# A change to a kernel

A Trainium2 kernel in raw Bass. Each change is traced through the code before it is run; then its result is given, and at the end why.

## The inputs

From the reference program:

~~~python
D_MODEL = 2048
BATCH = 1
SEQ = 512
DEPTH = 1
N_HEADS_A = 8
HEAD_DIM_A = 128
D_A = N_HEADS_A * HEAD_DIM_A
MOBA_BLOCK = 256
MOBA_TOPK = 3
Q_CHUNK = 32
N_BUCKETS = 32
MAX_DISTANCE = 128
N_HEADS_B = 8
QK_DIM_B = 128
V_DIM_B = 128
D_B_QK = N_HEADS_B * QK_DIM_B
D_B = N_HEADS_B * V_DIM_B
RET_CHUNK = 128
ROT_BASE = 10000.0
D_PLE = 256
EPS = 1e-6
SPLIT_SIZES = (D_A, D_A, D_A, D_A, D_B_QK, D_B_QK, D_B, D_B, D_MODEL, D_MODEL)
D_IN = sum(SPLIT_SIZES)
kernel_name = 'hybrid_moba_retention_gated_block'
_drawn_inputs = setup_inputs
def setup_inputs(seed: int = 0) -> dict:
    key = jax.random.key(seed)
    ks = jax.random.split(key, 13)
    f32 = jnp.float32
    nrm = lambda k, shape, s: jax.random.normal(k, shape, f32) * s
    return {
        'x': nrm(ks[0], (BATCH, SEQ, D_MODEL), 1.0),
        'p': nrm(ks[1], (DEPTH, BATCH, SEQ, D_PLE), 1.0),
        'g_mix': 1.0 + nrm(ks[2], (DEPTH, D_MODEL), 0.02),
        'w_in': nrm(ks[3], (DEPTH, D_MODEL, D_IN), D_MODEL ** -0.5),
        'w_a': nrm(ks[4], (DEPTH, D_A, D_MODEL), D_A ** -0.5),
        'w_b': nrm(ks[5], (DEPTH, D_B, D_MODEL), D_B ** -0.5),
        'w_out': nrm(ks[6], (DEPTH, D_MODEL, D_MODEL), D_MODEL ** -0.5),
        'g_ple': 1.0 + nrm(ks[7], (DEPTH, D_MODEL), 0.02),
        'w_ple_gate': nrm(ks[8], (DEPTH, D_MODEL, D_MODEL), D_MODEL ** -0.5),
        'w_ple_proj': nrm(ks[9], (DEPTH, D_PLE, D_MODEL), D_PLE ** -0.5),
        'rel_bias': nrm(ks[10], (N_BUCKETS, N_HEADS_A), 0.5),
        'g_final': 1.0 + nrm(ks[11], (D_MODEL,), 0.02),
    }
def setup_inputs(seed=0):
    import zlib
    import numpy as np
    out = dict(_drawn_inputs(seed))
    spreads = {}
    factors = {'g_mix': 4.705, 'g_ple': 8.0, 'rel_bias': 3.112, 'g_final': 2.905}
    for name, (base, spread) in spreads.items():
        noise = np.random.default_rng([zlib.crc32(name.encode()), seed]).standard_normal(out[name].shape)
        drawn = base * np.exp(spread * noise) if base else spread * noise
        out[name] = __import__('jax').numpy.asarray(drawn.astype(out[name].dtype))
    for name, factor in factors.items():
        out[name] = (out[name] * factor).astype(out[name].dtype)
    return out
~~~

## The kernel

This version passes the check below. Parts that the changes do not touch are left out, as marked.

~~~python
from contextlib import ExitStack
import numpy as np
import concourse.bass as bass
from concourse import mybir
P = 128
S, D = 512, 2048
NH, DH = 8, 128
D_A = NH * DH
D_PLE = 256
EPS = 1e-6
BUCKETS, MAX_DISTANCE = 32, 128
BLOCK = 256
ROT_BASE = 10000.0
CH = 512
KT = D // P
KY = D_A // P
TT = S // P
NC_ = D // CH
RAW = 8
SPLIT = 4
LEAD = SPLIT - 1
GATES = 4 * D_A * 2
REV = 640
MASK = -1.0e30
BIG = 1.0e38
KP = D_PLE // P
HEAD0 = NC_ * KP
MERGE0 = HEAD0 + 2 * NH * KT
MERGE_STEPS = 2 * (KT + KY)
# ... lines 30 to 32 left out
STEPS = LAST0 + 2 * KT
F32, F32R = mybir.dt.float32, mybir.dt.float32r
ACT = mybir.ActivationFunctionType
ALU = mybir.AluOpType
AX = mybir.AxisListType
COPY = ACT.Copy
# ... lines 39 to 59 left out
def hybrid_block(nc, x, p, g_mix, w_in, w_a, w_b, w_out, g_ple, w_ple_gate, w_ple_proj, rel_bias,
                 g_final, c_onehot, c_mask, c_cos, c_sin, c_decay, c_ident, out):
    x2d = x.rearrange("b s d -> (b s) d")
    p2d = p.rearrange("l b s d -> (l b s) d")
    out2d = out.rearrange("b s d -> (b s) d")
# ... lines 65 to 70 left out
    bias_row = nc.dram_tensor("bias_row", [NH, REV], F32)
    bias_rep = nc.dram_tensor("bias_rep", [NH * P * REV + REV], F32)
    ple_kept = nc.dram_tensor("ple_kept", [S, D], F32)
    top = [(nc.sbuf_base + 31) // 32 * 32]
    def at(name, shape, dt, offset):
        return nc.alloc_sbuf_tensor_at(name, shape, dt, offset=offset)
    def place(name, shape, dt=F32):
        offset = top[0]
        top[0] += (4 * int(np.prod(shape[1:])) + 31) // 32 * 32
        assert top[0] <= nc.sbuf_usable_end, (name, top[0])
        return at(name, shape, dt, offset), offset
    hT_hi, hT_at = place("hT_hi", [P, KT, S], F32R)
    hT_lo, _ = place("hT_lo", [P, KT, S], F32R)
    yT_hi, yT_at = place("yT_hi", [P, KT, S], F32R)
    yT_lo, _ = place("yT_lo", [P, KT, S], F32R)
    raw, _ = place("raw", [P, RAW, CH])
    w_hi, _ = place("w_hi", [P, SPLIT, CH], F32R)
    w_lo, _ = place("w_lo", [P, SPLIT, CH], F32R)
    pT_hi, _ = place("pT_hi", [P, 2, S], F32R)
    pT_lo, _ = place("pT_lo", [P, 2, S], F32R)
    ident, _ = place("ident", [P, P])
    ones, _ = place("ones", [P, P])
    gmix_col, _ = place("gmix_col", [P, KT])
    gple_col, _ = place("gple_col", [P, KT])
    eps_col, _ = place("eps_col", [P, 1])
    sq_x, _ = place("sq_x", [P, TT])
    rms_x, _ = place("rms_x", [P, TT])
    inv_x, _ = place("inv_x", [P, TT])
    sq1, _ = place("sq1", [P, TT, NC_])
    sum1, _ = place("sum1", [P, TT])
    rms1, _ = place("rms1", [P, TT])
    inv1, _ = place("inv1", [P, TT])
    half1, _ = place("half1", [P, TT])
    sq2, _ = place("sq2", [P, TT, NC_])
    sum2, _ = place("sum2", [P, TT])
    rms2, _ = place("rms2", [P, TT])
    inv2, _ = place("inv2", [P, TT])
    warm, _ = place("warm", [P, 2])
    k_sum, _ = place("k_sum", [P, 1])
    k_mean, _ = place("k_mean", [P, 1])
    finite, _ = place("finite", [P, 2])
    cap, _ = place("cap", [P, 2])
    neg_max, _ = place("neg_max", [P, TT])
    row_sum, _ = place("row_sum", [P, TT])
    row_inv, _ = place("row_inv", [P, TT])
    region = top[0]
    KIB = 1024
    assert region + 52 * KIB <= nc.sbuf_usable_end
    x_nat = at("x_nat", [P, TT, D], F32, region)
    p_nat = at("p_nat", [P, TT, D_PLE], F32, yT_at)
# ... lines 121 to 143 left out
    sin_sb = at("sin_sb", [P, S], F32, region + 50 * KIB)
    rot_cos = at("rot_cos", [P, S], F32, region + 16 * KIB)
    rot_sin = at("rot_sin", [P, S], F32, region + 18 * KIB)
    o_rms = at("o_rms", [P, S], F32, region + 20 * KIB)
    probs_hi = at("probs_hi", [P, 10 * P], F32R, region + 22 * KIB)
    probs_lo = at("probs_lo", [P, 10 * P], F32R, region + 27 * KIB)
    o_sq = at("o_sq", [P, S], F32, region + 32 * KIB)
    sq_junk = at("sq_junk", [P, D], F32, yT_at + 16 * KIB)
    ple_out = at("ple_out", [P, TT, D], F32, yT_at + 32 * KIB)
    merged = at("merged", [P, KT, S], F32, region)
    g_tanh = at("g_tanh", [P, 4, S], F32, region + 32 * KIB)
    x_res = at("x_res", [P, TT, D], F32, region)
    junk = at("junk", [P, CH], F32, region + 32 * KIB)
    pg_tanh = at("pg_tanh", [P, TT, CH], F32, region + 32 * KIB)
    ple = at("ple", [P, TT, D], F32, hT_at)
    gfin = at("gfin", [P, D], F32, hT_at + 32 * KIB)
    junk2 = at("junk2", [P, CH], F32, hT_at + 40 * KIB)
    with ExitStack() as ctx:
        bank = [ctx.enter_context(nc.psum_tensor(f"bank{i}", [P, CH], F32)) for i in range(8)]
        def sem(name):
            return ctx.enter_context(nc.semaphore(name))
        ident_landed, p_landed, x_landed = sem("ident_landed"), sem("p_landed"), [sem(f"x_landed{t}") for t in range(TT)]
        small_landed, rel_landed = sem("small_landed"), sem("rel_landed")
        sq_done, rms_done, inv_done, scaled = sem("sq_done"), sem("rms_done"), sem("inv_done"), sem("scaled")
        ones_set = sem("ones_set")
        bias_mm, bias_added, bias_stored, bias_spread = sem("bias_mm"), sem("bias_added"), sem("bias_stored"), sem("bias_spread")
        p_turned, p_hi, p_lo = sem("p_turned"), sem("p_hi"), sem("p_lo")
        x_turned, h_hi, h_lo = sem("x_turned"), sem("h_hi"), sem("h_lo")
# ... lines 172 to 181 left out
        biased, max_ready, exp_done = sem("biased"), sem("max_ready"), sem("exp_done")
        inv_ready, probs_ready = sem("inv_ready"), sem("probs_ready")
        p_turn, pT_hi_ready, pT_lo_ready = sem("p_turn"), sem("pT_hi_ready"), sem("pT_lo_ready")
        zs_ready, table_landed, rot_landed = sem("zs_ready"), sem("table_landed"), sem("rot_landed")
        rot_cos_done, rot_sin_done, rotated = sem("rot_cos_done"), sem("rot_sin_done"), sem("rotated")
        pv_done, osq_ready, mean_done, root_ready = sem("pv_done"), sem("osq_ready"), sem("mean_done"), sem("root_ready")
        oinv_ready, gated, y_ready, y_hi, y_lo = sem("oinv_ready"), sem("gated"), sem("y_ready"), sem("y_hi"), sem("y_lo")
        merged_ready, tanh_ready = sem("merged_ready"), sem("tanh_ready")
        m_hi, m_lo = sem("m_hi"), sem("m_lo")
        xres_landed, x1_sq = sem("xres_landed"), sem("x1_sq")
        ple_stored, ple_landed = sem("ple_stored"), sem("ple_landed")
        x1_turned, hp_hi, hp_lo = sem("x1_turned"), sem("hp_hi"), sem("hp_lo")
        sum1_ready, rms1_ready, inv1_ready, half1_ready = sem("sum1_ready"), sem("rms1_ready"), sem("inv1_ready"), sem("half1_ready")
# ... lines 195 to 197 left out
        out_ready, last_ready, out_stored = sem("out_ready"), sem("last_ready"), sem("out_stored")
        block = ctx.enter_context(nc.Block())
        def wait_sums(eng, j, group, last_step):
            if j < 3:
                eng.wait_ge(acc_done, group * 3 + (j + 1))
            else:
                eng.wait_ge(step_done, last_step + 1)
        def wait_last_sums(eng, t):
            if t % 2 == 0:
                eng.wait_ge(acc_done, 3 * (G_GATE + NC_ - 1) + t // 2 + 1)
            else:
                eng.wait_ge(step_done, LAST0 + (t // 2 + 1) * KT)
        G_HEAD = NC_
        G_MERGE = G_HEAD + 2 * NH
        G_OUT = G_MERGE + 4 * NC_
        G_GATE = G_OUT + NC_
        R_HEAD = NC_
        R_MERGE = R_HEAD + 2 * NH
        R_OUT = R_MERGE + 2 * NC_
        R_GATE = R_OUT + NC_
        def score_at(t):
            return P * (t * (t + 1) // 2)
        def decayed_at(t):
            return P * (t * TT - t * (t - 1) // 2)
        @block.sync
        def _(sp):
            sp.dma_start(ident[:, :], c_ident).then_inc(ident_landed, 16)
            sp.dma_start(p_nat[:, :, :], p2d.rearrange("(t p) d -> p t d", p=P)).then_inc(p_landed, 16)
            def vectors():
                with nc.allow_non_contiguous_dma(reason="two [2048] vectors, once"):
                    sp.dma_start(gmix_col[:, :], g_mix.rearrange("l (c p) -> p (l c)", p=P)).then_inc(small_landed, 16)
                    sp.dma_start(gple_col[:, :], g_ple.rearrange("l (c p) -> p (l c)", p=P)).then_inc(small_landed, 16)
                sp.dma_start(rel_sb[:, :], rel_bias).then_inc(rel_landed, 16)
                sp.dma_start(onehot[:, :], c_onehot).then_inc(rel_landed, 16)
                sp.dma_start(mask_row[:, :], c_mask).then_inc(rel_landed, 16)
            def load(step_mod, step, src, waits=True, pairs=False):
                slot = step_mod % RAW
                if waits:
                    sp.wait_ge(lo_ready, step - (RAW - 1))
                dst = raw[:, slot, :].rearrange("p (t c) -> p t c", c=src.shape[-1])
                if pairs:
                    src = src.rearrange("(c two) t n -> two c (t n)", two=2)
                    dst = raw[:, slot, :]
                sp.dma_start(dst, src).then_inc(raw_landed[slot], 16)
            def head_weights(k, family, h):
                cols = W_in[k * P:(k + 1) * P, family * 4 * D_A:(family + 1) * 4 * D_A]
                return cols.rearrange("p (t c) -> p t c", t=4)[:, :, bass.ds(h * DH, DH)]
            def weights(W, k, n):
                return W[k * P:(k + 1) * P, bass.ds(n * CH, CH)].rearrange("p (t c) -> p t c", t=1)
            for n in range(NC_):
                for k in range(KP):
                    load(KP * n + k, KP * n + k, weights(W_pp, k, n), waits=False)
            for t in range(TT):
                sp.dma_start(x_nat[:, t, :], x2d[t * P:(t + 1) * P, :]).then_inc(x_landed[t], 16)
            vectors()
            for k in range(KT):
                load(k, HEAD0 + k, head_weights(k, 0, 0))
            sp.wait_ge(bias_added, 2)
# ... lines 256 to 260 left out
            def bias_table(h):
                first = bias_rep[bass.ds(h * (P * REV) + (P - 1), P * (REV - 1))]
                return first.rearrange("(i r) -> i r", r=REV - 1)[:, 0:S]
# ... lines 264 to 313 left out
                for k in range(KT):
                    load(k, n * KT + (GATE0 + k), weights(W_pg, k, n))
            for half in range(2):
                for k in range(KT):
                    load(k, LAST0 + half * KT + k, weights(W_pg, k, NC_ - 1))
            for t in range(TT):
                own = D - CH if t < TT - 1 else D - 2 * CH
                sp.wait_ge(out_ready, t + 1)
                sp.dma_start(out2d[t * P:(t + 1) * P, 0:own], x_res[:, t, 0:own]).then_inc(out_stored, 16)
                sp.wait_ge(last_ready, t + 1 + (t == TT - 1))
                sp.dma_start(out2d[t * P:(t + 1) * P, own:], x_res[:, t, own:]).then_inc(out_stored, 16)
            sp.wait_ge(out_stored, 2 * 16 * TT)
        @block.tensor
        def _(pe):
            def passes(acc, st_hi, st_lo, mv_hi, mv_lo, first, last):
                pe.matmul(acc, st_hi, mv_hi, start=first, stop=False)
                pe.matmul(acc, st_hi, mv_lo, start=False, stop=False)
                return pe.matmul(acc, st_lo, mv_hi, start=False, stop=last)
            def parts_ready(step):
                pe.wait_ge(hi_ready, step + 1)
                pe.wait_ge(lo_ready, step + 1)
            def transposed_step(step_mod, step, accs, a_hi, a_lo, first, last, free=None):
                slot = step_mod % SPLIT
                parts_ready(step)
                for j in range(4):
                    if first and free is not None:
                        free(j)
                    hi, lo = w_hi[:, slot, j * P:(j + 1) * P], w_lo[:, slot, j * P:(j + 1) * P]
                    mm = passes(accs[j][:, :], hi, lo, a_hi, a_lo, first, last)
                    if last and j < 3:
                        mm.then_inc(acc_done, 1)
                mm.then_inc(step_done, 1)
            def natural_step(step_mod, step, accs, a_hi, a_lo, first, last, free=None, tiles=range(TT)):
                slot = step_mod % SPLIT
                parts_ready(step)
                for t in tiles:
                    if first and free is not None:
                        free(t)
                    mm = passes(accs[t][:, :], a_hi[:, t * P:(t + 1) * P], a_lo[:, t * P:(t + 1) * P],
                                w_hi[:, slot, :], w_lo[:, slot, :], first, last)
                    if last and t != tiles[-1]:
                        mm.then_inc(acc_done, 1)
                mm.then_inc(step_done, 1)
            low, high = bank[0:4], bank[4:8]
            pe.wait_ge(ident_landed, 16)
            pe.wait_ge(p_landed, 16)
            for c in range(KP):
                for t in range(TT):
                    mm = pe.transpose(bank[6 + c][:, t * P:(t + 1) * P], p_nat[:, t, c * P:(c + 1) * P], ident[:, :])
                mm.then_inc(p_turned, 1)
            for n in range(NC_):
                for k in range(KP):
                    if n == 0:
                        pe.wait_ge(p_hi, k + 1)
                        pe.wait_ge(p_lo, k + 1)
                    step = n * KP + k
                    natural_step(step, step, low, pT_hi[:, k, :], pT_lo[:, k, :], k == 0, k == KP - 1,
                                 lambda t: pe.wait_ge(bank_read[t], n) if n else None)
            pe.wait_ge(rel_landed, 48)
            for i in range(2):
                half = slice(i * REV // 2, (i + 1) * REV // 2)
                pe.matmul(bank[4 + i][0:NH, 0:REV // 2], rel_sb[:, :], onehot[:, half],
                          start=True, stop=True).then_inc(bias_mm, 1)
            def turn_x(c):
                if c >= 4:
                    pe.wait_ge(h_lo, c - 3)
                elif c < 2:
                    pe.wait_ge(bias_added, c + 1)
                for t in range(TT):
                    if c == 0:
                        pe.wait_ge(scaled, t + 1)
                    mm = pe.transpose(high[c % 4][:, t * P:(t + 1) * P], x_nat[:, t, c * P:(c + 1) * P], ident[:, :])
                mm.then_inc(x_turned, 1)
            def values_turned(J):
                pe.wait_ge(bank_read[2], J + (R_HEAD + 1))
                for t in range(TT):
                    mm = pe.transpose(high[3][:, t * P:(t + 1) * P], v_sb[:, t * P:(t + 1) * P], ident[:, :])
                mm.then_inc(v_turned, 1)
# ... lines 392 to 431 left out
            def retention(k, J):
# ... lines 433 to 435 left out
                if k == 4:
# ... lines 437 to 440 left out
                    for kt in range(TT - 1):
                        tile = slice(kt * P, (kt + 1) * P)
                        passes(high[kt][:, 0:S - kt * P], k_hi[:, tile], k_lo[:, tile],
                               q_hi[:, kt * P:], q_lo[:, kt * P:], True, True).then_inc(scores_done, 1)
                    pe.matmul(high[3][:, 0:P], k_sb[:, 3 * P:], q_sb[:, 3 * P:], start=True, stop=True
                              ).then_inc(scores_done, 1)
                if k == 9:
# ... lines 448 to 452 left out
                        a = decayed_at(kt)
                        passes(high[0][:, kt * P:], v_hi[:, kt, :], v_lo[:, kt, :],
                               probs_hi[:, a:a + S - kt * P], probs_lo[:, a:a + S - kt * P], kt == 0, False)
                    pe.matmul(high[0][:, (TT - 1) * P:], v_last[:, :], probs[:, decayed_at(TT - 1):], start=False,
                              stop=True).then_inc(pv_done, 1)
                if k == 11:
                    pe.wait_ge(osq_ready, J - NH + 1)
                    pe.matmul(high[1][:, :], ones[:, :], o_sq[:, :], start=True, stop=True).then_inc(mean_done, 1)
            def head_group(G, job):
                def free(j):
                    pe.wait_ge(bank_read[j], G + R_HEAD)
                for k in range(KT):
                    if isinstance(G, int) and G == 0:
                        pe.wait_ge(h_hi, k + 1)
                        pe.wait_ge(h_lo, k + 1)
                    transposed_step(k, G * KT + (HEAD0 + k), low, hT_hi[:, k, :], hT_lo[:, k, :], k == 0, k == KT - 1,
                                         free)
                    job(k)
# ... lines 471 to 478 left out
            def merge_group(n, base, job):
                def free_low(g):
                    return lambda j: pe.wait_ge(bank_read[j], g)
                def free_high(g, always):
                    return lambda j: pe.wait_ge(merge_read[j], g) if always else None
                for k in range(KT):
                    transposed_step(k, base + k, low, hT_hi[:, k, :], hT_lo[:, k, :], k == 0, k == KT - 1,
# ... lines 486 to 507 left out
            def turn_x1(n, i):
                for t in range(TT):
                    pe.wait_ge(bank_read[t], R_OUT + n + 1)
                if n == 0:
                    pe.wait_ge(merge_read[i], 2 * NC_)
                else:
                    pe.wait_ge(hp_lo, n * 4 + (i - 3))
                for t in range(TT):
                    mm = pe.transpose(high[i][:, t * P:(t + 1) * P],
                                      x_res[:, t, n * CH + i * P:n * CH + (i + 1) * P], ident[:, :])
                mm.then_inc(x1_turned, 1)
            def out_chunk(n, job):
                def free(t):
                    pe.wait_ge(bank_read[t], R_OUT + n)
                for k in range(KT):
                    if isinstance(n, int) and n == 0:
                        pe.wait_ge(m_hi, k + 1)
                        pe.wait_ge(m_lo, k + 1)
                    natural_step(k, n * KT + (OUT0 + k), low, hT_hi[:, k, :], hT_lo[:, k, :],
                                      k == 0, k == KT - 1, free)
                    job(k)
# ... lines 529 to 531 left out
            def gate_chunk(n):
                def free(t):
                    pe.wait_ge(bank_read[t], n + R_GATE)
                for k in range(KT):
                    if isinstance(n, int) and n == 0:
                        pe.wait_ge(hp_hi, k + 1)
                        pe.wait_ge(hp_lo, k + 1)
                    natural_step(k, n * KT + (GATE0 + k), low, yT_hi[:, k, :], yT_lo[:, k, :],
                                 k == 0, k == KT - 1, free)
                    if isinstance(n, int) and n == 0 and k in (3, 6, 9, 12):
                        turn_x1(NC_ - 1, (k - 3) // 3)
# ... lines 543 to 560 left out
        def tile_landed(eng, mod, step):
            use = step // RAW * 16 if isinstance(step, int) else (step - mod) * (16 // RAW)
            eng.wait_ge(raw_landed[mod], use + 16)
        def parts_free(eng, step):
            if not (isinstance(step, int) and step < SPLIT):
                eng.wait_ge(step_done, step - (SPLIT - 1))
        def raw_view(tile, pairs):
            return tile.rearrange("p (j c two) -> p j two c", j=4, two=2) if pairs else tile
        def split_view(tile, pairs):
            return tile.rearrange("p (j two c) -> p j two c", j=4, two=2) if pairs else tile
        @block.scalar
        def _(act):
            def split_hi(mod, step, pairs=False):
                if isinstance(step, int) and step >= STEPS:
                    return
                mod = mod % RAW
                tile_landed(act, mod, step)
                parts_free(act, step)
                act.activation(split_view(w_hi[:, mod % SPLIT, :], pairs), raw_view(raw[:, mod, :], pairs), COPY
                               ).then_inc(hi_ready, 1)
            def x_rms(t):
                act.wait_ge(x_landed[t], 16)
                act.activation(sq_junk[:, :], x_nat[:, t, :], ACT.Square, accum_out=sq_x[:, t:t + 1]).then_inc(sq_done, 1)
                act.wait_ge(sq_done, t + 1)
                act.activation(rms_x[:, t:t + 1], sq_x[:, t:t + 1], ACT.Sqrt, bias=eps_col[:, :], scale=1.0 / D
                               ).then_inc(rms_done, 1)
            for c in range(KP):
                act.wait_ge(p_turned, c + 1)
                act.activation(pT_hi[:, c, :], bank[6 + c][:, :], COPY).then_inc(p_hi, 1)
            for k in range(LEAD):
                split_hi(k, k)
            act.wait_ge(ones_set, 2)
            for n in range(NC_):
                for k in range(KP):
                    step = n * KP + k
                    split_hi(step + LEAD, step + LEAD)
                if n == 1:
                    x_rms(1)
                for t in (0, 1):
                    wait_sums(act, t, n, None)
                    act.activation(ple_out[:, t, n * CH:(n + 1) * CH], bank[t][:, :], COPY, scale=0.5
                                   ).then_inc(bank_read[t], 1)
                if n == 0:
                    x_rms(0)
                if n == 1:
                    x_rms(2)
                if n == 2:
                    x_rms(3)
            for n in range(NC_):
                for t in range(TT):
                    act.wait_ge(bank_read[t], n + 1)
                act.dma_start(ple_kept[:, n * CH:(n + 1) * CH].rearrange("(t p) c -> p t c", p=P),
                              ple_out[:, :, n * CH:(n + 1) * CH]).then_inc(ple_stored, 16)
            def h_part(c):
                act.wait_ge(x_turned, c + 1)
                act.wait_ge(small_landed, 32)
                act.activation(hT_hi[:, c, :], bank[4 + c % 4][:, :], COPY, scale=gmix_col[:, c:c + 1]).then_inc(h_hi, 1)
            def part_hi(src, dst):
                act.activation(dst, src, COPY).then_inc(qk_hi, 1)
            def values_hi(J):
                act.wait_ge(v_turned, J + 1)
                act.activation(v_hi[:, :, :].rearrange("p t d -> p (t d)"), bank[7][:, :], COPY).then_inc(v_hi_ready, 1)
# ... lines 623 to 642 left out
            def y_part(k, J):
                if k == 15:
                    act.wait_ge(y_ready, J + 2)
                    act.activation(yT_hi[:, bass.ds(J, 1), :].rearrange("p j s -> p (j s)"), y32[:, :], COPY).then_inc(y_hi, 1)
            def retention(k, J):
# ... lines 648 to 657 left out
                        act.wait_ge(probs_ready, J * TT + (2 * i + 2))
                        cols = slice(decayed_at(2 * i), decayed_at(2 * i + 2))
                        act.activation(probs_hi[:, cols], probs[:, cols], COPY).then_inc(w_hi_ready, 1)
                if k == 10:
                    act.wait_ge(pv_done, J + 1)
                    act.activation(o_sq[:, :], bank[4][:, :], ACT.Square).then_inc(osq_ready, 1)
                if k == 12:
                    act.wait_ge(mean_done, J - (NH - 1))
                    act.activation(o_rms[:, :], bank[5][:, :], ACT.Sqrt, bias=eps_col[:, :]).then_inc(root_ready, 1)
                y_part(k, J)
            def head_group(G, job, pairs, next_pairs):
                first = isinstance(G, int) and G == 0
                for k in range(KT):
                    split_hi(k + LEAD, G * KT + (HEAD0 + k + LEAD), pairs if k + LEAD < KT else next_pairs)
                    job(k)
                wait_sums(act, 0, G + G_HEAD, None)
                if not first:
                    act.wait_ge(scores_done, G * TT)
                act.activation(q_sb[:, :], bank[0][:, :], COPY, scale=float(DH) ** -0.5).then_inc(bank_read[0], 1)
                wait_sums(act, 2, G + G_HEAD, None)
                if not first:
                    act.wait_ge(v_turned, G)
                act.activation(v_sb[:, :], bank[2][:, :], COPY).then_inc(bank_read[2], 1)
                act.wait_ge(bank_read[3], G + (R_HEAD + 1))
                if not first:
                    act.wait_ge(zs_ready, G)
                act.activation(z_tanh[:, :], z_half[:, :], ACT.Tanh).then_inc(tanh_ready, 1)
# ... lines 685 to 716 left out
            def merged_part(c):
                act.wait_ge(merged_ready, c + 1)
                if c == 0:
                    act.wait_ge(step_done, OUT0 - KY)
                act.activation(hT_hi[:, c, :], merged[:, c, :], COPY, scale=0.5).then_inc(m_hi, 1)
            def hp_part(c):
                act.wait_ge(x1_turned, c + 1)
                act.activation(yT_hi[:, c, :], bank[4 + c % 4][:, :], COPY, scale=gple_col[:, c:c + 1]).then_inc(hp_hi, 1)
            def x1_square(n, t):
                act.wait_ge(bank_read[t], R_OUT + n + 1)
                if n or t:
                    act.wait_ge(x1_sq, n * TT + t)
                act.activation(junk[:, :], x_res[:, t, n * CH:(n + 1) * CH], ACT.Square,
                               accum_out=sq1[:, t, n:n + 1]).then_inc(x1_sq, 1)
# ... lines 731 to 749 left out
            def x2_square(t, n):
                if t or not (isinstance(n, int) and n == 0):
                    act.wait_ge(x2_sq, n * TT + t)
                act.wait_ge(x2_ready, n * TT + (t + 1))
                act.activation(junk2[:, :], x_res[:, t, bass.ds(n * CH, CH)], ACT.Square,
                               accum_out=sq2[:, t, bass.ds(n, 1)]).then_inc(x2_sq, 1)
# ... lines 756 to 782 left out
            def last_tanh(t):
                act.wait_ge(x2_ready, last * TT + t - 3)
                wait_last_sums(act, t)
                act.activation(pg_tanh[:, t, :], bank[t][:, :], ACT.Tanh, scale=half1[:, t:t + 1]
                               ).then_inc(bank_read[t], 1)
            def last_root(t):
                act.wait_ge(sum2_ready, t + 1)
                act.activation(rms2[:, t:t + 1], sum2[:, t:t + 1], ACT.Sqrt, bias=eps_col[:, :], scale=1.0 / D
                               ).then_inc(rms2_ready, 1)
            def last_scale(t):
                act.wait_ge(inv2_ready, t + 1)
                act.wait_ge(x2_scaled, last * TT)
                chunks = slice(0, (last if t < TT - 1 else last - 1) * CH)
                act.activation(x_res[:, t, chunks], x_res[:, t, chunks], COPY, scale=inv2[:, t:t + 1]
                               ).then_inc(out_ready, 1)
            for k in range(KT):
                split_hi(k + LEAD, LAST0 + k + LEAD)
                if k in (1, 4, 7, 10):
                    x2_square(k // 3, last - 1)
# ... lines 802 to 824 left out
        def _(dve):
            def split_lo(mod, step, pairs=False):
                if isinstance(step, int) and step >= STEPS:
                    return
                mod = mod % RAW
                tile_landed(dve, mod, step)
                parts_free(dve, step)
                dve.wait_ge(hi_ready, step + 1)
                dve.tensor_tensor(split_view(w_lo[:, mod % SPLIT, :], pairs), raw_view(raw[:, mod, :], pairs),
                                  split_view(w_hi[:, mod % SPLIT, :].bitcast(F32), pairs),
                                  ALU.subtract).then_inc(lo_ready, 1)
            dve.memset(eps_col[:, :], EPS).then_inc(ones_set, 1)
            dve.memset(ones[:, :], 1.0 / P).then_inc(ones_set, 1)
            dve.memset(k_sum[:, :], 0.0).then_inc(y_ready, 1)
            dve.memset(k_mean[:, :], 0.0).then_inc(rotated, 1)
            def x_scale(t):
                dve.wait_ge(rms_done, t + 1)
                dve.reciprocal(inv_x[:, t:t + 1], rms_x[:, t:t + 1]).then_inc(inv_done, 1)
                dve.wait_ge(inv_done, t + 1)
                dve.tensor_scalar(x_nat[:, t, :], x_nat[:, t, :], inv_x[:, t:t + 1], None, ALU.mult).then_inc(scaled, 1)
            for c in range(KP):
                dve.wait_ge(p_hi, c + 1)
                dve.tensor_tensor(pT_lo[:, c, :], bank[6 + c][:, :], pT_hi[:, c, :].bitcast(F32), ALU.subtract
                                  ).then_inc(p_lo, 1)
            for k in range(LEAD):
                split_lo(k, k)
            for n in range(NC_):
                for k in range(KP):
                    split_lo(n * KP + k + LEAD, n * KP + k + LEAD)
                for t in (2, 3):
                    wait_sums(dve, t, n, n * KP + KP - 1)
                    dve.tensor_scalar(ple_out[:, t, n * CH:(n + 1) * CH], bank[t][:, :], 0.5, None, ALU.mult
                                      ).then_inc(bank_read[t], 1)
                if n == 1:
                    x_scale(0)
                if n == 2:
                    x_scale(1)
                    x_scale(2)
                    x_scale(3)
            for i in range(2):
                half = slice(i * REV // 2, (i + 1) * REV // 2)
                dve.wait_ge(bias_mm, i + 1)
                dve.tensor_tensor(bias_vec[:, half], bank[4 + i][0:NH, 0:REV // 2], mask_row[:, half], ALU.add
                                  ).then_inc(bias_added, 1)
            def h_part(c):
                dve.wait_ge(h_hi, c + 1)
                dve.scalar_tensor_tensor(out=hT_lo[:, c, :], in0=bank[4 + c % 4][:, :], scalar=gmix_col[:, c:c + 1],
                                         in1=hT_hi[:, c, :].bitcast(F32), op0=ALU.mult, op1=ALU.subtract
                                         ).then_inc(h_lo, 1)
            def silu(J):
                dve.wait_ge(tanh_ready, J + 1)
                dve.scalar_tensor_tensor(out=z_half[:, :], in0=z_tanh[:, :], scalar=1.0, in1=z_half[:, :],
                                         op0=ALU.add, op1=ALU.mult).then_inc(zs_ready, 1)
            def part_lo(J, i, src, hi, dst):
                dve.wait_ge(qk_hi, J * 2 + (i + 1))
                dve.tensor_tensor(dst, src, hi.bitcast(F32), ALU.subtract).then_inc(qk_lo, 1)
            def values_lo(J):
                dve.wait_ge(v_hi_ready, J + 1)
                dve.tensor_tensor(v_lo[:, :, :].rearrange("p t d -> p (t d)"), bank[7][:, :],
                                  v_hi[:, :, :].rearrange("p t d -> p (t d)").bitcast(F32), ALU.subtract
                                  ).then_inc(v_lo_ready, 1)
                dve.tensor_copy(v_last[:, :], bank[7][:, (TT - 1) * P:]).then_inc(v_lo_ready, 1)
            def y_part(k, J):
                if k == 15:
                    dve.wait_ge(y_hi, J + 1)
                    dve.tensor_tensor(yT_lo[:, bass.ds(J, 1), :].rearrange("p j s -> p (j s)"), y32[:, :],
                                      yT_hi[:, bass.ds(J, 1), :].rearrange("p j s -> p (j s)").bitcast(F32),
                                      ALU.subtract).then_inc(y_lo, 1)
# ... lines 893 to 948 left out
            def retention(k, J):
# ... lines 950 to 958 left out
                for i, src in enumerate((q_sb, k_sb)):
                    if k == i:
                        dve.wait_ge(bank_read[i], J + (R_HEAD + 1))
                        dve.wait_ge(rotated, b * 2 + (i + 1))
                        dve.tensor_tensor(rot_cos[:, :], src[:, :], cos_sb[:, :], ALU.mult).then_inc(rot_cos_done, 1)
                        for lo, hi in ((0, 64), (64, 0)):
                            dve.tensor_tensor(rot_sin[lo:lo + 64, :], src[hi:hi + 64, :], sin_sb[hi:hi + 64, :], ALU.mult
# ... lines 966 to 976 left out
                for i in range(2):
                    if k == 7 + i:
                        dve.wait_ge(w_hi_ready, b * 2 + (i + 1))
                        cols = slice(decayed_at(2 * i), decayed_at(2 * i + 2))
                        dve.tensor_tensor(probs_lo[:, cols], probs[:, cols], probs_hi[:, cols].bitcast(F32), ALU.subtract
                                          ).then_inc(w_lo_ready, 1)
                if k == 13:
                    dve.wait_ge(root_ready, b + 1)
                    dve.reciprocal(o_rms[:, :], o_rms[:, :]).then_inc(oinv_ready, 1)
                    dve.tensor_tensor(y32[:, :], bank[4][:, :], z_half[:, :], ALU.mult).then_inc(gated, 1)
                    dve.wait_ge(oinv_ready, b + 1)
                    dve.wait_ge(gated, b + 1)
                    dve.tensor_tensor(y32[:, :], y32[:, :], o_rms[:, :], ALU.mult).then_inc(y_ready, 1)
                y_part(k, J)
            def head_group(G, job, pairs, next_pairs):
                first = isinstance(G, int) and G == 0
                for k in range(KT):
                    split_lo(k + LEAD, G * KT + (HEAD0 + k + LEAD), pairs if k + LEAD < KT else next_pairs)
                    job(k)
                wait_sums(dve, 1, G + G_HEAD, None)
                if not first:
                    dve.wait_ge(scores_done, G * TT)
                dve.tensor_copy(k_sb[:, :], bank[1][:, :]).then_inc(bank_read[1], 1)
                wait_sums(dve, 3, G + G_HEAD, G * KT + (HEAD0 + KT - 1))
                dve.tensor_scalar(z_half[:, :], bank[3][:, :], 0.5, None, ALU.mult).then_inc(bank_read[3], 1)
            for c in range(4):
                h_part(c)
# ... lines 1004 to 1038 left out
            def merged_part(c):
                dve.wait_ge(m_hi, c + 1)
                dve.scalar_tensor_tensor(out=hT_lo[:, c, :], in0=merged[:, c, :], scalar=0.5,
                                         in1=hT_hi[:, c, :].bitcast(F32), op0=ALU.mult, op1=ALU.subtract
                                         ).then_inc(m_lo, 1)
            def hp_part(c):
                dve.wait_ge(hp_hi, c + 1)
                dve.scalar_tensor_tensor(out=yT_lo[:, c, :], in0=bank[4 + c % 4][:, :], scalar=gple_col[:, c:c + 1],
                                         in1=yT_hi[:, c, :].bitcast(F32), op0=ALU.mult, op1=ALU.subtract
                                         ).then_inc(hp_lo, 1)
# ... lines 1049 to 1066 left out
            def x2_times_g(t, n):
                dve.wait_ge(x2_sq, n * TT + (t + 1))
                chunk = x_res[:, t, bass.ds(n * CH, CH)]
                dve.tensor_tensor(chunk, chunk, gfin[:, bass.ds(n * CH, CH)], ALU.mult).then_inc(x2_scaled, 1)
            def x2(t, n):
                dve.wait_ge(bank_read[t], n + (R_GATE + 1))
                dve.scalar_tensor_tensor(out=pg_tanh[:, t, :], in0=pg_tanh[:, t, :], scalar=1.0,
                                         in1=ple[:, t, bass.ds(n * CH, CH)], op0=ALU.add, op1=ALU.mult
                                         ).then_inc(pg_added, 1)
                dve.wait_ge(pg_added, n * TT + (t + 1))
                chunk = x_res[:, t, bass.ds(n * CH, CH)]
                dve.tensor_tensor(chunk, chunk, pg_tanh[:, t, :], ALU.add).then_inc(x2_ready, 1)
            def gate_chunk(n):
                first = isinstance(n, int) and n == 0
                for k in range(KT):
                    split_lo(k + LEAD, n * KT + (GATE0 + k + LEAD))
                    if first:
# ... lines 1084 to 1088 left out
                        if k == 8:
                            dve.wait_ge(rms1_ready, 1)
                            dve.reciprocal(inv1[:, :], rms1[:, :]).then_inc(inv1_ready, 1)
                            dve.wait_ge(inv1_ready, 1)
                            dve.tensor_scalar(half1[:, :], inv1[:, :], 0.5, None, ALU.mult).then_inc(half1_ready, 1)
                    else:
                        x2_of_chunk(k, n - 1)
            def x2_of_chunk(k, n):
                if k in (0, 3, 6, 9):
                    x2(k // 3, n)
                if k in (2, 5, 8, 11):
                    x2_times_g(k // 3, n)
# ... lines 1101 to 1106 left out
            def last_sum(t):
                dve.wait_ge(x2_sq, last * TT + t + 1)
                dve.tensor_reduce(sum2[:, t:t + 1], sq2[:, t, :], AX.X, ALU.add).then_inc(sum2_ready, 1)
            def last_inv(t):
                dve.wait_ge(rms2_ready, t + 1)
                dve.reciprocal(inv2[:, t:t + 1], rms2[:, t:t + 1]).then_inc(inv2_ready, 1)
            def last_scale(t):
                dve.wait_ge(inv2_ready, t + 1)
                if t == TT - 1:
                    chunk = x_res[:, t, (last - 1) * CH:last * CH]
                    dve.tensor_scalar(chunk, chunk, inv2[:, t:t + 1], None, ALU.mult).then_inc(last_ready, 1)
                dve.scalar_tensor_tensor(out=x_res[:, t, last * CH:], in0=x_res[:, t, last * CH:], scalar=inv2[:, t:t + 1],
                                         in1=gfin[:, last * CH:], op0=ALU.mult, op1=ALU.mult).then_inc(last_ready, 1)
            for k in range(KT):
                split_lo(k + LEAD, LAST0 + k + LEAD)
                x2_of_chunk(k, last - 1)
            for k in range(KT):
                split_lo(k + LEAD, LAST0 + KT + k + LEAD)
                if k in (1, 2):
# ... lines 1126 to 1141 left out
INPUTS = ["x", "p", "g_mix", "w_in", "w_a", "w_b", "w_out", "g_ple", "w_ple_gate", "w_ple_proj", "rel_bias",
          "g_final"]
def kernel(**inputs):
# ... lines 1145 to 1150 left out
    for name, a in given.items():
        arrays[f"in_{name}"] = a
        args[name] = nc.dram_tensor(f"in_{name}", a.shape, mybir.dt.from_np(a.dtype), kind="ExternalInput").ap()
    out = nc.dram_tensor("out", inputs["x"].shape, F32, kind="ExternalOutput").ap()
# ... lines 1155 to 1158 left out
~~~

## The check

Each version is built for the chip and then run in the instruction-level simulator with its race detector on. The run must end, and the outputs must be finite and agree with the reference within bounds. A version can fail by a data race, a semaphore race, a deadlock, NaN or inf, wrong values, a read of memory that it has not written, or a refusal by the build. The simulator fills memory that was never written with NaN and refuses most reads of bytes that still belong to an earlier tile.

## Change 1, to the kernel above

~~~diff
--- before.py
+++ after.py
@@ -89,7 +89,7 @@
     pT_hi, _ = place("pT_hi", [P, 2, S], F32R)
     pT_lo, _ = place("pT_lo", [P, 2, S], F32R)
     ident, _ = place("ident", [P, P])
-    ones, _ = place("ones", [P, P])
+    ones, _ = place("ones", [P, P], F32R)
     gmix_col, _ = place("gmix_col", [P, KT])
     gple_col, _ = place("gple_col", [P, KT])
     eps_col, _ = place("eps_col", [P, 1])
@@ -147,7 +147,9 @@
     o_rms = at("o_rms", [P, S], F32, region + 20 * KIB)
     probs_hi = at("probs_hi", [P, 10 * P], F32R, region + 22 * KIB)
     probs_lo = at("probs_lo", [P, 10 * P], F32R, region + 27 * KIB)
-    o_sq = at("o_sq", [P, S], F32, region + 32 * KIB)
+    o_sq = at("o_sq", [P, S], F32, region + 38 * KIB)
+    osq_hi = at("osq_hi", [P, S], F32R, region + 32 * KIB)
+    osq_lo = at("osq_lo", [P, S], F32R, region + 34 * KIB)
     sq_junk = at("sq_junk", [P, D], F32, yT_at + 16 * KIB)
     ple_out = at("ple_out", [P, TT, D], F32, yT_at + 32 * KIB)
     merged = at("merged", [P, KT, S], F32, region)
@@ -222,7 +224,6 @@
         @block.sync
         def _(sp):
             sp.dma_start(ident[:, :], c_ident).then_inc(ident_landed, 16)
-            sp.dma_start(p_nat[:, :, :], p2d.rearrange("(t p) d -> p t d", p=P)).then_inc(p_landed, 16)
             def vectors():
                 with nc.allow_non_contiguous_dma(reason="two [2048] vectors, once"):
                     sp.dma_start(gmix_col[:, :], g_mix.rearrange("l (c p) -> p (l c)", p=P)).then_inc(small_landed, 16)
@@ -246,6 +247,9 @@
                 return W[k * P:(k + 1) * P, bass.ds(n * CH, CH)].rearrange("p (t c) -> p t c", t=1)
             for n in range(NC_):
                 for k in range(KP):
+                    if n == 0:
+                        sp.dma_start(p_nat[:, :, k * P:(k + 1) * P],
+                                     p2d[:, k * P:(k + 1) * P].rearrange("(t p) d -> p t d", p=P)).then_inc(p_landed, 16)
                     load(KP * n + k, KP * n + k, weights(W_pp, k, n), waits=False)
             for t in range(TT):
                 sp.dma_start(x_nat[:, t, :], x2d[t * P:(t + 1) * P, :]).then_inc(x_landed[t], 16)
@@ -317,11 +321,15 @@
                 for k in range(KT):
                     load(k, LAST0 + half * KT + k, weights(W_pg, k, NC_ - 1))
             for t in range(TT):
-                own = D - CH if t < TT - 1 else D - 2 * CH
-                sp.wait_ge(out_ready, t + 1)
-                sp.dma_start(out2d[t * P:(t + 1) * P, 0:own], x_res[:, t, 0:own]).then_inc(out_stored, 16)
-                sp.wait_ge(last_ready, t + 1 + (t == TT - 1))
-                sp.dma_start(out2d[t * P:(t + 1) * P, own:], x_res[:, t, own:]).then_inc(out_stored, 16)
+                own = D - CH if t < 2 else D - 2 * CH
+                ready = t + 1 if t < 2 else 2 * t
+                for of_act in ((True, False) if t < 2 else (False, True)):
+                    if of_act:
+                        sp.wait_ge(out_ready, t + 1)
+                    else:
+                        sp.wait_ge(last_ready, ready)
+                    part = slice(0, own) if of_act else slice(own, D)
+                    sp.dma_start(out2d[t * P:(t + 1) * P, part], x_res[:, t, part]).then_inc(out_stored, 16)
             sp.wait_ge(out_stored, 2 * 16 * TT)
         @block.tensor
         def _(pe):
@@ -356,8 +364,8 @@
                 mm.then_inc(step_done, 1)
             low, high = bank[0:4], bank[4:8]
             pe.wait_ge(ident_landed, 16)
-            pe.wait_ge(p_landed, 16)
             for c in range(KP):
+                pe.wait_ge(p_landed, 16 * (c + 1))
                 for t in range(TT):
                     mm = pe.transpose(bank[6 + c][:, t * P:(t + 1) * P], p_nat[:, t, c * P:(c + 1) * P], ident[:, :])
                 mm.then_inc(p_turned, 1)
@@ -456,8 +464,9 @@
                     pe.matmul(high[0][:, (TT - 1) * P:], v_last[:, :], probs[:, decayed_at(TT - 1):], start=False,
                               stop=True).then_inc(pv_done, 1)
                 if k == 11:
-                    pe.wait_ge(osq_ready, J - NH + 1)
-                    pe.matmul(high[1][:, :], ones[:, :], o_sq[:, :], start=True, stop=True).then_inc(mean_done, 1)
+                    pe.wait_ge(osq_ready, (J - NH) * 3 + 3)
+                    pe.matmul(high[1][:, :], ones[:, :], osq_hi[:, :], start=True, stop=False)
+                    pe.matmul(high[1][:, :], ones[:, :], osq_lo[:, :], start=False, stop=True).then_inc(mean_done, 1)
             def head_group(G, job):
                 def free(j):
                     pe.wait_ge(bank_read[j], G + R_HEAD)
@@ -585,9 +594,10 @@
                 act.activation(rms_x[:, t:t + 1], sq_x[:, t:t + 1], ACT.Sqrt, bias=eps_col[:, :], scale=1.0 / D
                                ).then_inc(rms_done, 1)
             for c in range(KP):
+                split_hi(c, c)
                 act.wait_ge(p_turned, c + 1)
                 act.activation(pT_hi[:, c, :], bank[6 + c][:, :], COPY).then_inc(p_hi, 1)
-            for k in range(LEAD):
+            for k in range(KP, LEAD):
                 split_hi(k, k)
             act.wait_ge(ones_set, 2)
             for n in range(NC_):
@@ -596,6 +606,8 @@
                     split_hi(step + LEAD, step + LEAD)
                 if n == 1:
                     x_rms(1)
+                if n == 2:
+                    x_rms(3)
                 for t in (0, 1):
                     wait_sums(act, t, n, None)
                     act.activation(ple_out[:, t, n * CH:(n + 1) * CH], bank[t][:, :], COPY, scale=0.5
@@ -604,8 +616,6 @@
                     x_rms(0)
                 if n == 1:
                     x_rms(2)
-                if n == 2:
-                    x_rms(3)
             for n in range(NC_):
                 for t in range(TT):
                     act.wait_ge(bank_read[t], n + 1)
@@ -661,6 +671,7 @@
                 if k == 10:
                     act.wait_ge(pv_done, J + 1)
                     act.activation(o_sq[:, :], bank[4][:, :], ACT.Square).then_inc(osq_ready, 1)
+                    act.activation(osq_hi[:, :], bank[4][:, :], ACT.Square).then_inc(osq_ready, 1)
                 if k == 12:
                     act.wait_ge(mean_done, J - (NH - 1))
                     act.activation(o_rms[:, :], bank[5][:, :], ACT.Sqrt, bias=eps_col[:, :]).then_inc(root_ready, 1)
@@ -792,7 +803,7 @@
             def last_scale(t):
                 act.wait_ge(inv2_ready, t + 1)
                 act.wait_ge(x2_scaled, last * TT)
-                chunks = slice(0, (last if t < TT - 1 else last - 1) * CH)
+                chunks = slice(0, (last if t < 2 else last - 1) * CH)
                 act.activation(x_res[:, t, chunks], x_res[:, t, chunks], COPY, scale=inv2[:, t:t + 1]
                                ).then_inc(out_ready, 1)
             for k in range(KT):
@@ -834,7 +845,7 @@
                                   split_view(w_hi[:, mod % SPLIT, :].bitcast(F32), pairs),
                                   ALU.subtract).then_inc(lo_ready, 1)
             dve.memset(eps_col[:, :], EPS).then_inc(ones_set, 1)
-            dve.memset(ones[:, :], 1.0 / P).then_inc(ones_set, 1)
+            dve.memset(ones[:, :].bitcast(F32), 1.0 / P).then_inc(ones_set, 1)
             dve.memset(k_sum[:, :], 0.0).then_inc(y_ready, 1)
             dve.memset(k_mean[:, :], 0.0).then_inc(rotated, 1)
             def x_scale(t):
@@ -843,24 +854,23 @@
                 dve.wait_ge(inv_done, t + 1)
                 dve.tensor_scalar(x_nat[:, t, :], x_nat[:, t, :], inv_x[:, t:t + 1], None, ALU.mult).then_inc(scaled, 1)
             for c in range(KP):
+                split_lo(c, c)
                 dve.wait_ge(p_hi, c + 1)
                 dve.tensor_tensor(pT_lo[:, c, :], bank[6 + c][:, :], pT_hi[:, c, :].bitcast(F32), ALU.subtract
                                   ).then_inc(p_lo, 1)
-            for k in range(LEAD):
+            for k in range(KP, LEAD):
                 split_lo(k, k)
             for n in range(NC_):
                 for k in range(KP):
                     split_lo(n * KP + k + LEAD, n * KP + k + LEAD)
+                if n in (1, 2):
+                    x_scale(2 * (n - 1))
                 for t in (2, 3):
                     wait_sums(dve, t, n, n * KP + KP - 1)
                     dve.tensor_scalar(ple_out[:, t, n * CH:(n + 1) * CH], bank[t][:, :], 0.5, None, ALU.mult
                                       ).then_inc(bank_read[t], 1)
-                if n == 1:
-                    x_scale(0)
-                if n == 2:
-                    x_scale(1)
-                    x_scale(2)
-                    x_scale(3)
+                if n in (1, 2):
+                    x_scale(2 * n - 1)
             for i in range(2):
                 half = slice(i * REV // 2, (i + 1) * REV // 2)
                 dve.wait_ge(bias_mm, i + 1)
@@ -980,6 +990,10 @@
                         cols = slice(decayed_at(2 * i), decayed_at(2 * i + 2))
                         dve.tensor_tensor(probs_lo[:, cols], probs[:, cols], probs_hi[:, cols].bitcast(F32), ALU.subtract
                                           ).then_inc(w_lo_ready, 1)
+                if k == 10:
+                    dve.wait_ge(osq_ready, b * 3 + 2)
+                    dve.tensor_tensor(osq_lo[:, :], o_sq[:, :], osq_hi[:, :].bitcast(F32), ALU.subtract
+                                      ).then_inc(osq_ready, 1)
                 if k == 13:
                     dve.wait_ge(root_ready, b + 1)
                     dve.reciprocal(o_rms[:, :], o_rms[:, :]).then_inc(oinv_ready, 1)
@@ -1112,11 +1126,11 @@
                 dve.reciprocal(inv2[:, t:t + 1], rms2[:, t:t + 1]).then_inc(inv2_ready, 1)
             def last_scale(t):
                 dve.wait_ge(inv2_ready, t + 1)
-                if t == TT - 1:
+                dve.scalar_tensor_tensor(out=x_res[:, t, last * CH:], in0=x_res[:, t, last * CH:], scalar=inv2[:, t:t + 1],
+                                         in1=gfin[:, last * CH:], op0=ALU.mult, op1=ALU.mult).then_inc(last_ready, 1)
+                if t >= 2:
                     chunk = x_res[:, t, (last - 1) * CH:last * CH]
                     dve.tensor_scalar(chunk, chunk, inv2[:, t:t + 1], None, ALU.mult).then_inc(last_ready, 1)
-                dve.scalar_tensor_tensor(out=x_res[:, t, last * CH:], in0=x_res[:, t, last * CH:], scalar=inv2[:, t:t + 1],
-                                         in1=gfin[:, last * CH:], op0=ALU.mult, op1=ALU.mult).then_inc(last_ready, 1)
             for k in range(KT):
                 split_lo(k + LEAD, LAST0 + k + LEAD)
                 x2_of_chunk(k, last - 1)
~~~

### Trace

1. The diff in order.
 - `ones` becomes F32R.
 - `o_sq` moves to region+38 KiB. `osq_hi` (+32 KiB) and `osq_lo` (+34 KiB) are new, 2 KiB each.
 - The `p_nat` load becomes two column-half DMAs, both on `p_landed`, placed before weight loads 0 and 1. PE waits `16 * (c + 1)` per half (banks 6, 7).
 - The output stores are reordered, with a new `own` and `ready`.
 - The mean matmul becomes two F32R passes into bank 5, and `osq_ready` counts 3 per head.
 - ScalarE takes `split_hi(c, c)` before each `pT_hi`. `x_rms(3)` moves earlier.
 - ScalarE gains a second Square, and its `last_scale` chunks change for t=2.
 - VectorE has `ones` memset through a bitcast, `split_lo(c, c)` first, `x_scale` spread out, the `osq_lo` subtract, and `last_scale` reordered with chunk `last-1` also for t=2.

2. `ones`: the bytes are 1/128 = 2^-7, a power of two, so the bitcast memset leaves a value that any shortened mantissa holds exactly. The printed consumer is the mean matmul, whose moving operands are now F32R as well, so both sides match. Whether an omitted line in retention uses `ones` is not visible.

3. Placement: `probs_lo` starts at +27 KiB and holds 1280 × 4 = 5 KiB, ending at +32 KiB exactly. `osq_hi` covers 32 to 34, `osq_lo` 34 to 36, `o_sq` 38 to 40. `sin_sb` is at 50. The tensors of lines 121 to 143 are left out, so overlap with them cannot be decided. The region assert covers 52 KiB, so all three are in bounds.

4. The p load. SP issues `p_nat[:, :, 0:128]` with `.then_inc(p_landed, 16)`, then raw slot 0, then `p_nat[:, :, 128:256]` with `.then_inc(p_landed, 16)`, then raw slot 1. The early weight loads pass `waits=False`, so nothing holds SP between the two p DMAs and both are in flight.
 PE at c=0 runs `pe.wait_ge(p_landed, 16 * (c + 1))`, value 16. Can increments of the second DMA help to meet it? The Trainium skill, on the DMA page, states that each SDMA engine posts its own +1 when its share lands, and that two DMAs in flight on one semaphore can let a wait for 16·(k+1) pass before DMA k has landed, with stale partitions observed. Thus 10 increments from the first half and 6 from the second make 16. Each DMA has its 128 partitions outermost, so 16 engines each.

5. Does any other line order them? `pe.wait_ge(ident_landed, 16)` concerns only `ident`. PE's first transposes read `p_nat[:, t, 0:128]` straight after the wait, and no raw-slot wait precedes them on PE. The same skill page denies FIFO completion per issuing engine, so the shared SP queue does not help. Before the change one DMA owned `p_landed` and the wait was its full count. At c=1 the value 32 is the complete total, so that wait is sound. The c=0 wait stays ambiguous, and nothing closes it.

6. Contrast with the other shared semaphores printed: `small_landed` is awaited at 32, `rel_landed` at 48 and `out_stored` at 128, all full totals. `x_landed` is one semaphore per tile. `raw_landed[slot]` is reused only after `lo_ready` shows the old tile consumed. The partial wait on `p_landed` differs from each of these.

7. Start order: ScalarE `split_hi(0,0)` needs only raw 0, then `p_turned` 1, then `split_hi(1,1)`. VectorE `split_lo(0,0)` needs `hi_ready` 1, then `p_hi` 1. PE needs no split before its transposes. No cycle appears, and `hi_ready` still counts 1, 2, 3 in step order.

8. Norm order: ScalarE runs `x_rms` 0 (end n=0), 1 (n=1 before sums), 2 (end n=1), 3 (n=2 before sums). VectorE runs `x_scale` 0 and 1 around n=1's reads, 2 and 3 around n=2's. Counts of `sq_done`, `rms_done` and `inv_done` stay in order.
 `x_scale(2)` delays bank 2 reads of n=2 until `x_rms(2)`, which needs only the n=1 sums. `x_rms(3)` follows ScalarE's split 8, which needs `step_done` 5. Step 4 needs `bank_read[t]` at 2, given by n=1's evacuations. That closes.

9. `osq_ready`, head b=0: ScalarE gives 1 and 2, VectorE waits 2 and gives 3, PE waits 3. For head 1, ScalarE first waits `pv_done` 2, raised by a matmul PE issues after its wait for 3, so head 1's increments cannot stand in for VectorE's. Middle head b=4: VectorE waits 14, PE 15. Last b=7: 23 and 24.
 The overwrites of `o_sq` and `osq_hi` follow the same `pv_done`. VectorE overwrites `osq_lo` after head 1's value 5, behind the earlier mean matmul, as matmuls complete in order.

10. Progress at k=10: VectorE's `split_lo(13)` needs step 9 done, and PE's job 9 follows step 9. ScalarE then squares bank 4, and PE needs the result at job 11, with parts 10 and 11 already split. Bank 4 is not read by VectorE until `root_ready`. `osq_hi + osq_lo` rebuilds the square, so the values hold.

11. Tail: `last_ready` becomes 1, 2, then 3,4 for t=2 and 5,6 for t=3, matching `ready` of 1, 2, 4, 6. ScalarE scales chunks 0 to 2 for t<2 and 0 to 1 for t≥2; VectorE takes the rest and SP's `own` agrees. The `inv2_ready` wait orders VectorE after its earlier writes to chunk 2.

12. Weighing: progress, tail and three-part square hold on the printed lines. The first fault met is PE's opening wait for `p_landed` 16, which two unordered DMAs can satisfy in mixed shares. It is a semaphore race at its root, and the possible stale read of `p_nat` is its consequence. The forecast is a report on that wait; the unseen region map is a smaller doubt.

Verdict before the run: it fails with a semaphore race (chance of passing: 15 in 100).

### Result

The version failed with a semaphore race.

~~~text
SemaphoreRace: PE (I-1374) waits for semaphore $101 p_landed >= 16, which can be met by SP (I-131) (incremented it to 16) and also by SP (I-133) (incremented it to 32): on hardware the wait may pass after either.
~~~

## Trying a fix

Step 4 found it: PE (I-1374) waits at c=0 for `p_landed` >= 16, while SP (I-131) and SP (I-133), the two half loads, raise the same semaphore to 16 and 32. Each half needs its own semaphore and a wait for 16.

~~~diff
--- before.py
+++ after.py
@@ -165,5 +165,6 @@
         def sem(name):
             return ctx.enter_context(nc.semaphore(name))
-        ident_landed, p_landed, x_landed = sem("ident_landed"), sem("p_landed"), [sem(f"x_landed{t}") for t in range(TT)]
+        ident_landed, x_landed = sem("ident_landed"), [sem(f"x_landed{t}") for t in range(TT)]
+        p_landed = [sem(f"p_landed{c}") for c in range(KP)]
         small_landed, rel_landed = sem("small_landed"), sem("rel_landed")
         sq_done, rms_done, inv_done, scaled = sem("sq_done"), sem("rms_done"), sem("inv_done"), sem("scaled")
@@ -250,5 +251,5 @@
                     if n == 0:
                         sp.dma_start(p_nat[:, :, k * P:(k + 1) * P],
-                                     p2d[:, k * P:(k + 1) * P].rearrange("(t p) d -> p t d", p=P)).then_inc(p_landed, 16)
+                                     p2d[:, k * P:(k + 1) * P].rearrange("(t p) d -> p t d", p=P)).then_inc(p_landed[k], 16)
                     load(KP * n + k, KP * n + k, weights(W_pp, k, n), waits=False)
             for t in range(TT):
@@ -366,5 +367,5 @@
             pe.wait_ge(ident_landed, 16)
             for c in range(KP):
-                pe.wait_ge(p_landed, 16 * (c + 1))
+                pe.wait_ge(p_landed[c], 16)
                 for t in range(TT):
                     mm = pe.transpose(bank[6 + c][:, t * P:(t + 1) * P], p_nat[:, t, c * P:(c + 1) * P], ident[:, :])
~~~

Each half now has one DMA and one semaphore, so 16 is the complete count and the second load cannot help to meet the first wait. The split load stays. KP is 2, so one semaphore is added. What remains is the unseen region map around `osq_hi`, `osq_lo` and the moved `o_sq`, or another fault that the stopped run hid; the other printed counts balance, so a pass is likely. Chance of passing: 88 in 100.

The patched version passed the check.

The patched version was not run on a chip, but its pass confirms that the race on `p_landed` is gone and that the check finds no second fault behind it. The patch cures the fault: both half loads stay in flight, PE still starts on the first half alone, and each wait asks only for its own half. It gives up one more semaphore.

## Why change 1 failed

When DMAs that an engine has not yet waited for share a semaphore, its wait below the full total is sound only if the increments that it does not count are ordered after it, or after those that it counts. The increments of SP (I-133) are ordered after neither PE's wait for 16 nor those of SP (I-131). Before the change one load owned the semaphore, so the wait was for its total. On a chip PE could transpose columns that had not fully landed.

The trace in hindsight. The forecast before the run was right, and steps 4 and 5 decided it.

Step 9 is false in "For head 1, ScalarE first waits `pv_done` 2". The code has `act.wait_ge(pv_done, J + 1)`, and retention's J starts at 8, since `J - NH + 1` and `J - (NH - 1)` give 1 for its first head. Head b=1 therefore waits for 10. The ordering argued there still stands.

Step 3 left overlap in the region open. The patched version keeps those offsets and passed, so the check found no fault in them; the left-out lines still do not show the map.

To carry over. When several DMAs share a semaphore, as after a load is split, check every wait below the full total: if the DMAs can be in flight together, the partial value does not name which has landed.
